# A change to a kernel

A Trainium2 kernel in Tile for eight cores. Each change is traced through the code before it is run; then its result is given, and at the end why.

## The inputs

From the reference program:

~~~python
D_MODEL = 2048
BATCH = 1
SEQ = 1024
DEPTH = 1
CTX_LEN = 256
GRID_W = 64
MIX_WIDTH = D_MODEL
M_WIDTH = MIX_WIDTH // 2
R_WIDTH = MIX_WIDTH - M_WIDTH
M_HEADS = 4
M_DV = M_WIDTH // M_HEADS
M_DQK = M_DV // 2
M_QK = M_HEADS * M_DQK
M_CHUNK = 64
R_BLOCKS = 16
R_BLOCK = R_WIDTH // R_BLOCKS
CONV_W = 4
CONV_PAD = (1, 2)
LRU_C = 8.0
EPS = 1e-6
IN_SIZES = (M_QK, M_QK, M_WIDTH, M_WIDTH, M_WIDTH, 4 * M_HEADS, R_WIDTH, R_WIDTH)
IN_WIDTH = sum(IN_SIZES)
IN_SPLITS = [int(s) for s in np.cumsum(IN_SIZES)[:-1]]
kernel_name = 'hymba_mlstm_rglru_prefix_dit'
_first_inputs = setup_float32
_narrow_inputs = setup_float32
~~~

The reference program's inputs, by name, type and shape, before any split over the cores:

~~~text
x: bfloat16 [1, 1024, 2048]
c: bfloat16 [1, 2048]
ctx: bfloat16 [1, 256, 2048]
c_ctx: bfloat16 [2048]
w_mod: bfloat16 [1, 2048, 6144]
b_mod: bfloat16 [1, 6144]
norm_g: bfloat16 [1, 2048]
w_in: bfloat16 [1, 2048, 6160]
b_gate: bfloat16 [1, 16]
conv_qk_w: bfloat16 [1, 4, 1024]
conv_qk_b: bfloat16 [1, 1024]
m_norm_g: bfloat16 [1, 1024]
conv_r_w: bfloat16 [1, 4, 1024]
conv_r_b: bfloat16 [1, 1024]
w_rg: bfloat16 [1, 2, 2, 16, 64, 64]
b_rg: bfloat16 [1, 2, 2, 1024]
lru_lambda: bfloat16 [1, 2, 1024]
w_out: bfloat16 [1, 2048, 2048]
final_g: bfloat16 [2048]
~~~

## The kernel

This version passes the check below. Parts that the changes do not touch are left out, as marked.

~~~python
from concourse import mybir
import concourse.bass as bass
from concourse.libnrt import PhysicalAddress, get_dma_mask_from_physical, logical_to_physical_core_id
import math
bf = mybir.dt.bfloat16
f32 = mybir.dt.float32
ACT = mybir.ActivationFunctionType
OP = mybir.AluOpType
GROUPS = [list(range(8))]
AXES = ("core_a", "core_b", "hbm")
EPS = 1e-6
def input_shard_spec():
    return {
        "ctx": (None, AXES, None),
        "conv_r_w": (None, None, AXES),
        "conv_r_b": (None, AXES),
        "w_rg": (None, None, None, AXES, None, None),
        "b_rg": (None, None, None, AXES),
        "lru_lambda": (None, None, AXES),
        "m_norm_g": (None, AXES),
    }
def kernel(tc, ins, outs):
    nc = tc.nc
    pid = nc.partition_id()
    head = pid // 2
    half = pid % 2
    V, S, G, T = nc.vector, nc.scalar, nc.gpsimd, nc.tensor
    with (
        tc.sbuf_pool(name="sb", bufs=1) as sb,
        tc.psum_pool(name="ps", bufs=8) as psp,
        tc.tile_pool(name="dr", bufs=1, space=bass.MemoryType.DRAM) as dr,
    ):
        def st(shape, dt=f32, name=None, tag=None, bufs=None):
            kw = {}
            if tag is not None:
                kw["tag"] = tag
            if bufs is not None:
                kw["bufs"] = bufs
            return sb.tile(shape, dt, name=name, **kw)
        def bank(name, dt=f32):
            return psp.tile([128, 512 if dt == f32 else 1024], dt, name=name, tag="b")
        def mm(out, lhsT, rhs, start, stop):
            T.matmul(out, lhsT, rhs, start=start, stop=stop, skip_group_check=True)
        def gate(tile_ap, src):
            G.tensor_copy(out=tile_ap, in_=src)
        onesf = st([128, 128], f32, "onesf")
        G.memset(onesf[:], 1.0)
        identf = st([128, 128], f32, "identf")
        G.affine_select(out=identf[:], in_=onesf[:], pattern=[[-1, 128]], compare_op=OP.is_equal, fill=0.0, base=0, channel_multiplier=1)
        ident = st([128, 128], bf, "ident")
        V.tensor_copy(out=ident[:], in_=identf[:])
        epst = st([128, 1], f32, "epst")
# ... lines 53 to 77 left out
        wrg = st([128, 16, 128], bf, "wrg", tag="wrg")
        def wload(t, c0, off, n=4):
            for i in range(n):
                m = 16 // n
                nc.sync.dma_start(out=t[:, i * m:(i + 1) * m, c0:c0 + 128], in_=win[:, i * m:(i + 1) * m, bass.ds(off, 128)])
# ... lines 83 to 87 left out
        G.affine_select(out=tri[:, 0, :], in_=onesf[:], pattern=[[1, 128]], compare_op=OP.is_ge, fill=0.0, base=0, channel_multiplier=-1)
        G.affine_select(out=tri[:, 1, :], in_=onesf[:], pattern=[[-1, 128]], compare_op=OP.is_ge, fill=0.0, base=0, channel_multiplier=1)
        trib = st([128, 2, 128], bf, "trib")
        G.tensor_copy(out=trib[:], in_=tri[:])
        LKC = math.log(0.25 * 128 ** -0.5)
# ... lines 93 to 95 left out
        S.activation(out=cth[:], in_=cc[:], func=ACT.Tanh, scale=0.5)
        cs = st([128, 16, 2], bf, "cs")
        V.scalar_tensor_tensor(out=cs[:].rearrange("p k v -> p v k"), in0=cth[:], scalar=1.0, in1=cc[:], op0=OP.add, op1=OP.mult)
# ... lines 99 to 105 left out
        V.tensor_copy(out=vta[:], in_=vpa[:, 0:64])
        bmod, ng = vta[:, 0:48], vta[:, 48:64]
        modl = st([128, 4, 2], f32, "modl")
        V.tensor_scalar(out=modl[:], in0=mps[:, 0:8].rearrange("p (g v) -> p g v", v=2), scalar1=0.5, scalar2=None, op0=OP.mult)
# ... lines 110 to 126 left out
        wrgd = st([128, 4, 128], bf, "wrgd")
# ... lines 128 to 135 left out
        fgh = st([128, 1024], bf, "fgh")
        nc.sync.dma_start(out=fgh[:], in_=ins["final_g"][bass.ds(half * 1024, 1024)].partition_broadcast(128))
        with tc.collective(replica_groups=GROUPS, shared_outs=[modg[:]], sems=1) as c:
            (r,) = c.sems
            c.remote_dma_broadcast_einops(modg[:], modl[:], remote_sem=r, repeat="R p g v -> S p R g v")
            c.wait_inc(r, 16, acquire=[modg[:]])
        mg = modg[:].rearrange("p r g v -> p (r g) v")
        s1 = st([128, 16, 2], f32, "s1")
        s2 = st([128, 16, 2], f32, "s2")
        V.tensor_tensor(out=s2[:], in0=mg[:, 0:16, :], in1=bmod[:, 0:16].unsqueeze(2).broadcast_to([128, 16, 2]), op=OP.add)
        V.tensor_tensor(out=s1[:], in0=mg[:, 16:32, :], in1=bmod[:, 16:32].unsqueeze(2).broadcast_to([128, 16, 2]), op=OP.add)
        V.scalar_tensor_tensor(out=s1[:], in0=s1[:], scalar=1.0, in1=ng.unsqueeze(2).broadcast_to([128, 16, 2]), op0=OP.add, op1=OP.mult)
# ... lines 148 to 150 left out
        S.activation(out=ssx[:, 2:3], in_=epst[:], func=ACT.Sqrt)
        S.activation(out=junk2[:], in_=cx[:], func=ACT.Square, accum_out=ssx[0:32, 1:2])
        S.activation(out=ssx[0:32, 3:4], in_=ssx[0:32, 1:2], func=ACT.Sqrt, scale=1.0 / 2048, bias=epst[0:32, :])
        S.activation(out=junk[:, 0:1024], in_=xo[:, 0:1024], func=ACT.Square, accum_out=ssx[:, 0:1])
        V.scalar_tensor_tensor(out=junk[:, 1024:2048], in0=xo[:, 1024:2048], scalar=1.0, in1=xo[:, 1024:2048], op0=OP.mult, op1=OP.mult, accum_out=ssx[:, 4:5])
        V.tensor_tensor(out=ssx[:, 5:6], in0=ssx[:, 0:1], in1=ssx[:, 4:5], op=OP.add)
        S.activation(out=ssx[:, 2:3], in_=ssx[:, 5:6], func=ACT.Sqrt, scale=1.0 / 2048, bias=epst[:])
        V.reciprocal(out=ssx[:, 2:3], in_=ssx[:, 2:3])
        V.reciprocal(out=ssx[0:32, 3:4], in_=ssx[0:32, 3:4])
        xn = st([128, 2048], bf, "xn", tag="xcv")
        cn = st([32, 2048], bf, "cn", tag="a1")
        V.tensor_scalar(out=xn[:], in0=xo[:], scalar1=ssx[:, 2:3], scalar2=None, op0=OP.mult)
        V.tensor_scalar(out=cn[:], in0=cx[:], scalar1=ssx[0:32, 3:4], scalar2=None, op0=OP.mult)
        hxs = [st([128, 4, 160], bf, f"hxs{i}", tag=("tr", "ti", "th", "a2")[i]) for i in range(4)]
        hx = [st([128, 8, 4, 160], bf, f"hx{i}", tag=f"hx{i}") for i in range(4)]
        tcp = bank("tcp", bf)
        for k in range(16):
            T.transpose(tcp[:, k * 32:(k + 1) * 32], cn[:, k * 128:(k + 1) * 128], ident[0:32, 0:32])
        for i in range(4):
            tp = bank(f"tp{i}", bf)
            for kk in range(4):
                k = i * 4 + kk
                T.transpose(tp[:, kk * 128:(kk + 1) * 128], xn[:, k * 128:(k + 1) * 128], ident[:])
            for kk in range(4):
                k = i * 4 + kk
                V.tensor_scalar(out=hxs[i][:, kk, 0:128], in0=tp[:, kk * 128:(kk + 1) * 128], scalar1=s1[:, k, 0:1], scalar2=s2[:, k, 0:1], op0=OP.mult, op1=OP.add)
                S.activation(out=hxs[i][:, kk, 128:160], in_=tcp[:, k * 32:(k + 1) * 32], func=ACT.Identity, scale=s1[:, k, 1:2], bias=s2[:, k, 1:2])
        gate(wqk[0:1, 0:1, 0:1], hxs[3][0:1, 3:4, 0:1])
        wload(wqk, 0, qoff, 2)
        hg = hxs[3][0:1, 3, 0:1]
        gate(vec[32:33, 0:1], hg)
        gate(wv[0:1, 0, 128:129], hg)
        V.tensor_copy(out=wv[:, :, 128:132], in_=wg16[:, :, bass.ds(head, 4, step=4)])
        bgs = st([128, 4], f32, "bgs")
        gate(bgs[0:1, 0:1], hg)
        V.tensor_copy(out=bgs[:], in_=bg16[:, bass.ds(head, 4, step=4)])
        gBs = st([128, 128], bf, "gBs")
        gate(gBs[0:1, 0:1], hg)
        V.tensor_scalar(out=gBs[:], in0=gB[:], scalar1=0.25, scalar2=None, op0=OP.mult)
        with tc.collective(replica_groups=GROUPS, shared_outs=[h[:] for h in hx], sems=4) as c:
            for i in range(4):
                c.remote_dma_broadcast_einops(hx[i][:], hxs[i][:], remote_sem=c.sems[i], repeat="R p k t -> S p R k t")
            for i in range(4):
                c.wait_inc(c.sems[i], 16, acquire=[hx[i][:]])
        hc = [st([128, 4, 8, 32], bf, f"hc{i}") for i in range(4)]
        for i in range(4):
            V.tensor_copy(out=hc[i][:].rearrange("p k r t -> p r k t"), in_=hx[i][:, :, :, 128:160])
        def lat(k, r0, nr):
            return hx[k // 4][:, r0:r0 + nr, k % 4, 0:128]
        def ctxk(k, r0, nr):
            return hc[k // 4][:, k % 4, r0:r0 + nr, :].rearrange("p a b -> p (a b)")
        vps = bank("vps", bf)
        T.transpose(vps[:, 0:64], vec[:], ident[0:64, 0:64])
        vt_ = st([128, 32], f32, "vecT")
        V.tensor_copy(out=vt_[:], in_=vps[:, 0:32])
        cw = {"q": vt_[:, 0:4], "r": vt_[:, 5:9]}
        cb = {"q": vt_[:, 4:5], "r": vt_[:, 9:10]}
        brg = vt_[:, 10:14]
        lam = vt_[:, 14:16]
# ... lines 210 to 215 left out
        V.tensor_scalar(out=hcb[:], in0=cb["q"], scalar1=0.5, scalar2=None, op0=OP.mult)
        hb = st([128, 4], f32, "hb")
        V.tensor_scalar(out=hb[:], in0=brg, scalar1=0.5, scalar2=None, op0=OP.mult)
# ... lines 219 to 236 left out
        for i in range(4):
# ... lines 238 to 240 left out
            S.copy(vt[:, i * 3:i * 3 + m, 0:128], pv[:, :, 0:128])
        def padded(name):
            lt = st([128, 1027], bf, name + "_l", tag="pl", bufs=2)
            ct = st([128, 259], bf, name + "_c", tag="pc", bufs=2)
            for t, n in ((lt, 1027), (ct, 259)):
                G.memset(t[:, 0:1], 0.0)
                G.memset(t[:, n - 2:n], 0.0)
            return lt, ct
        def conv(lt, ct, key):
            for src, s0, o, n in ((ct, 0, 0, 256), (lt, 0, 256, 512), (lt, 512, 768, 512)):
                p = bank(f"cv{key}{o}")
                for j in range(4):
                    mm(p[:, 0:n], dgw[key][:, j, :], src[:, s0 + j:s0 + j + n], start=(j == 0), stop=(j == 3))
                yield p[:, 0:n], o, n
# ... lines 255 to 260 left out
        qkp = [bank(f"qkp{h}") for h in range(3)]
        def pass2(h, k0, k1):
            for k in range(k0, k1):
                if h < 2:
                    mm(qkp[h][:], wqk[:, k, :], lat(k, h * 4, 4), start=(k == 0), stop=(k == 15))
                else:
                    mm(qkp[h][:, 0:256], wqk[:, k, :], ctxk(k, 0, 8), start=(k == 0), stop=(k == 15))
            if k1 == 16:
                if h < 2:
                    S.copy(lt[:, 1 + h * 512:513 + h * 512], qkp[h][:])
                else:
                    S.copy(ct[:, 1:257], qkp[h][:, 0:256])
# ... lines 273 to 275 left out
        V.tensor_copy(out=gfl[:, 20:22], in_=lam)
        V.tensor_copy(out=gi[:, 0, :], in_=ga[:, :, 0])
        V.tensor_copy(out=gi[:, 1, 0:2], in_=ga[:, 1::-1, 2])
        V.tensor_copy(out=gi[:, 1, 2:10], in_=ga[:, 9:1:-1, 2])
        V.tensor_copy(out=gf[:, 0, :], in_=ga[:, :, 1])
        V.tensor_copy(out=gf[:, 1, 0:2], in_=ga[:, 1::-1, 3])
        V.tensor_copy(out=gf[:, 1, 2:10], in_=ga[:, 9:1:-1, 3])
# ... lines 283 to 285 left out
        S.activation(out=e0[:], in_=gfl[:], func=ACT.Abs)
        S.activation(out=e0[:], in_=e0[:], func=ACT.Exp, scale=-1.0)
        S.activation(out=e1[:], in_=e0[:], func=ACT.Ln, bias=1.0)
        V.scalar_tensor_tensor(out=lf[:].rearrange("p a b -> p (a b)"), in0=gfl[:, 0:20], scalar=0.0, in1=e1[:, 0:20], op0=OP.min, op1=OP.subtract)
        sm = st([128, 12], f32, "sm")
        V.tensor_scalar(out=sm[:, 6:8], in0=lam, scalar1=-1.0, scalar2=0.0, op0=OP.mult, op1=OP.max)
        V.tensor_tensor(out=sm[:, 6:8], in0=sm[:, 6:8], in1=e1[:, 20:22], op=OP.add)
        V.tensor_scalar(out=sm[:, 8:10], in0=sm[:, 6:8], scalar1=-4.0, scalar2=None, op0=OP.mult)
        V.tensor_scalar(out=sm[:, 10:12], in0=sm[:, 6:8], scalar1=4.0, scalar2=None, op0=OP.mult)
# ... lines 295 to 301 left out
        V.tensor_copy(out=bt[:], in_=gp[:, 0:40].rearrange("p (x a b) -> p x a b", x=2, a=2))
        at = st([128, 2, 10], f32, "at")
        V.tensor_tensor(out=at[:], in0=gi[:], in1=bt[:, 0], op=OP.subtract)
# ... lines 305 to 308 left out
        A = st([10, 2, 128], f32, "A")
        V.tensor_tensor_scan(out=A[:, 0, :], data0=gp2[0:10, 0:128], data1=onesf[0:10, :], initial=-3.0e38, op0=OP.max, op1=OP.mult)
        V.tensor_tensor_scan(out=A[:, 1, ::-1], data0=gp2[0:10, 255:127:-1], data1=onesf[0:10, :], initial=-3.0e38, op0=OP.max, op1=OP.mult)
        dg = st([10, 2, 10], f32, "dg")
        V.tensor_scalar(out=dg[:, 0, :], in0=identf[0:10, 0:10], scalar1=A[:, 0, 127:128], scalar2=None, op0=OP.mult)
        V.tensor_scalar(out=dg[:, 1, :], in0=identf[0:10, 0:10], scalar1=A[:, 1, 0:1], scalar2=None, op0=OP.mult)
# ... lines 315 to 320 left out
        V.tensor_copy(out=al[:, 0], in_=gp3[:, 0:20].rearrange("p (a b) -> p a b", a=2))
        V.tensor_copy(out=al[:, 1], in_=gp3[:, 32:52].rearrange("p (a b) -> p a b", a=2))
        mp = st([128, 2, 11], f32, "mp")
        V.memset(mp[:, :, 0:1], 0.0)
        for d in range(2):
            V.tensor_tensor_scan(out=mp[:, d, 1:11], data0=al[:, 0, d, :], data1=bt[:, 1, d, :], initial=0.0, op0=OP.max, op1=OP.add)
        mpv = mp[:, :, 0:10]
        ex = st([128, 4, 2, 10], f32, "ex")
        mx = st([128, 2, 2, 10], f32, "mx")
        V.tensor_tensor(out=mx[:, 0], in0=mpv, in1=al[:, 1], op=OP.max)
        V.tensor_tensor(out=mx[:, 1], in0=mpv, in1=al[:, 0], op=OP.max)
        V.tensor_tensor(out=ex[:, 0], in0=mpv, in1=mx[:, 0], op=OP.subtract)
        V.scalar_tensor_tensor(out=ex[:, 1], in0=bt[:, 0], scalar=-1.0, in1=mx[:, 0], op0=OP.mult, op1=OP.subtract)
        V.scalar_tensor_tensor(out=ex[:, 2], in0=at[:], scalar=LKC, in1=mx[:, 1], op0=OP.add, op1=OP.subtract)
        V.tensor_tensor(out=ex[:, 3], in0=mpv, in1=mx[:, 1], op=OP.subtract)
        S.activation(out=ex[:], in_=ex[:], func=ACT.Exp)
        inter, enm, wgt, dec = (ex[:, i] for i in range(4))
        qx = st([128, 2, 10], f32, "qx")
        V.tensor_tensor(out=qx[:], in0=mpv, in1=at[:], op=OP.max)
        scr = dr.tile([10, 2, 128], f32, name="scr")
        nc.sync.dma_start(out=scr[:], in_=A[:])
        AB = st([128, 8, 2, 128], f32, "AB", tag="t8a")
        nc.sync.dma_start(out=AB[:], in_=scr[2:10].partition_broadcast(128))
        pass2(1, 6, 16)
        acc = st([128, 1280], bf, "qkacc", tag="qkacc")
        tt = st([128, 1280], bf, "qkt", tag="xo")
        for p, o, n in conv(lt, ct, "q"):
            V.tensor_scalar(out=acc[:, o:o + n], in0=p, scalar1=cb["q"], scalar2=None, op0=OP.add)
            S.activation(out=tt[:, o:o + n], in_=p, func=ACT.Tanh, scale=0.5, bias=hcb[:])
        qkl = st([128, 1280], bf, "qkl", tag="qb")
        V.scalar_tensor_tensor(out=qkl[:], in0=tt[:], scalar=1.0, in1=acc[:], op0=OP.add, op1=OP.mult)
        xcv = st([128, 1280], f32, "xcv", tag="xcv")
        for p, o, n in conv(xl, xc_, "r"):
            V.tensor_scalar(out=xcv[:, o:o + n], in0=p, scalar1=cb["r"], scalar2=None, op0=OP.add)
        xcb = st([128, 1280], bf, "xcb", tag="xcb")
        G.tensor_copy(out=xcb[:], in_=xcv[:])
        qkx = st([128, 2, 1280], bf, "qkx")
        with tc.collective(replica_groups=GROUPS, shared_outs=[qkx[:]], sems=2) as c:
            passed = c.remote_sem_update_broadcast(c.sems[1]).ins
            for arm in tc.SwitchCoreId([mybir.EngineType.Pool], n=128):
                rank = arm.logical % 8
                def phys(r):
                    return logical_to_physical_core_id(arm.logical - rank + r, arm.node_id_4, trn_type="TRN2")
                for r in (rank ^ 1, rank):
                    pa = PhysicalAddress.from_phys(phys(r), node_id=arm.node_id_4)
                    mask = get_dma_mask_from_physical(phys(rank), phys(r))
                    assert bin(mask).count("1") == 16
                    c.remote_dma(qkx[:, rank % 2, :], qkl[:], remote_sem=c.sems[0], pid=pa.pnc, routing_id=pa.rid, dma_engine_mask=mask)
            c.wait_inc(c.sems[0], 32, acquire=[qkx[:]], expected_ns=3000)
            c.wait_inc(c.sems[1], passed.remote_sem_inc(), acquire=[qkx[:]])
        qb, kb = qkx[:, 0, :], qkx[:, 1, :]
        xo2 = st([128, 2, 1024], bf, "xo2", tag="xo")
        for t in range(2):
            for j in range(8):
                nc.sync.dma_start(out=xo2[j * 16:(j + 1) * 16, t, :], in_=xv[bass.ds(head * 16 + t * 8 + j, 1), :, bass.ds(half * 1024, 1024)].rearrange("a r d -> (a r) d"))
        wo = [st([128, 4, 1024], bf, f"wo{i}", tag=f"wo{i}") for i in range(4)]
        for i in range(4):
            gate(wo[i][0:1, 0:1, 0:1], AB[0:1, 0, 0:1, 0:1])
            nc.sync.dma_start(out=wo[i][:], in_=wov[:, i * 4:(i + 1) * 4, bass.ds(half * 1024, 1024)])
        E = st([128, 2, 8, 128], bf, "E", tag="wxr")
        args = []
        for d in range(2):
            arg = st([128, 8, 128], f32, f"arg{d}", tag="t8b")
            args.append(arg)
            for j in range(8):
                V.tensor_scalar(out=arg[:, j, :], in0=AB[:, j, d, :], scalar1=qx[:, d, j + 2:j + 3], scalar2=at[:, d, j + 2:j + 3], op0=OP.max, op1=OP.subtract)
            S.activation(out=E[:, d], in_=arg[:], func=ACT.Exp, scale=-1.0, bias=lkc[:])
            V.tensor_tensor(out=E[:, d], in0=E[:, d], in1=trib[:, d].unsqueeze(1).broadcast_to([128, 8, 128]), op=OP.mult)
        w2 = st([128, 2, 1280], bf, "w2", tag="w2")
        aa, gg2, hs = [], [], []
        for d in range(2):
            rp = [bank(f"rp{d}{i}") for i in range(3)]
            ip = [bank(f"ip{d}{i}") for i in range(3)]
            tr = st([128, 1280], bf, f"tr{d}", tag="tr")
            ti = st([128, 1280], bf, f"ti{d}", tag="ti")
            for i in range(3):
                n0, n = i * 512, (512 if i < 2 else 256)
                mm(rp[i][:, 0:n], wrgd[:, d * 2, :], xcb[:, n0:n0 + n], start=True, stop=True)
                mm(ip[i][:, 0:n], wrgd[:, d * 2 + 1, :], xcb[:, n0:n0 + n], start=True, stop=True)
                S.activation(out=tr[:, n0:n0 + n], in_=rp[i][:, 0:n], func=ACT.Tanh, scale=0.5, bias=hb[:, d * 2:d * 2 + 1])
                S.activation(out=ti[:, n0:n0 + n], in_=ip[i][:, 0:n], func=ACT.Tanh, scale=0.5, bias=hb[:, d * 2 + 1:d * 2 + 2])
            c1, c1n = sm[:, 8 + d:9 + d], sm[:, 10 + d:11 + d]
            a = st([128, 1280], f32, f"a{d}", tag=f"a{d}" if d else "a")
            th = st([128, 1280], bf, f"th{d}", tag="th")
            S.activation(out=a[:], in_=tr[:], func=ACT.Exp, scale=c1, bias=c1)
            S.activation(out=th[:], in_=tr[:], func=ACT.Tanh, scale=c1n, bias=c1n)
            a2 = st([128, 1280], bf, f"a2{d}", tag="a2")
            G.tensor_tensor(out=a2[:], in0=a[:], in1=a[:], op=OP.mult)
            V.scalar_tensor_tensor(out=w2[:, d], in0=a2[:], scalar=1.0, in1=th[:], op0=OP.add, op1=OP.mult)
            g = st([128, 1280], bf, f"g{d}", tag=f"g{d}" if d else "g")
            V.scalar_tensor_tensor(out=g[:], in0=ti[:], scalar=1.0, in1=xcv[:], op0=OP.add, op1=OP.mult)
            aa.append(a)
            gg2.append(g)
        kT = st([128, 10, 128], bf, "kT", tag="wk")
        for i in range(2):
            kp = bank(f"kT{i}", bf)
            for n in range(5):
                T.transpose(kp[:, n * 128:(n + 1) * 128], kb[:, (i * 5 + n) * 128:(i * 5 + n + 1) * 128], ident[:])
            S.copy(kT[:, i * 5:(i + 1) * 5, :], kp[:, 0:640].rearrange("p (a b) -> p a b", b=128))
# ... lines 420 to 422 left out
        for d in range(2):
            for j in range(9):
                V.tensor_scalar(out=Vw[d][:, j, :], in0=vt[:, nat[d][j], :], scalar1=wgt[:, d, j:j + 1], scalar2=None, op0=OP.mult)
        P = st([128, 2, 8, 128], bf, "P", tag="t8b")
        for i in range(2):
            sp = bank(f"sp{i}")
            for c in range(4):
                n = 2 + i * 4 + c
                mm(sp[:, c * 128:(c + 1) * 128], kb[:, n * 128:(n + 1) * 128], qb[:, n * 128:(n + 1) * 128], start=(c == 0), stop=True)
            spv = sp[:].rearrange("p (a b) -> p a b", b=128)
            V.tensor_tensor(out=P[:, 0, i * 4:(i + 1) * 4, :], in0=spv, in1=E[:, 0, i * 4:(i + 1) * 4, :], op=OP.mult)
            e1v = E[:, 1, 7 - i * 4::-1, :] if i else E[:, 1, 7:3:-1, :]
            V.tensor_tensor(out=P[:, 1, i * 4:(i + 1) * 4, :], in0=spv, in1=e1v, op=OP.mult)
        tot = st([128, 2, 8, 129], f32, "tot", tag="t8a")
        Cs = st([128, 2, 2, 129], f32, "Cs")
        Cb = st([128, 2, 8, 129], bf, "Cb", tag="wv")
        for b3 in range(3):
            ups = []
            for d in range(2):
                up = bank(f"up{d}{b3}")
                for x3 in range(3):
                    j = b3 * 3 + x3
                    mm(up[:, x3 * 129:(x3 + 1) * 129], kT[:, nat[d][j], :], Vw[d][:, j, :], start=(x3 == 0), stop=True)
                ups.append(up)
            for x3 in range(3):
                j = b3 * 3 + x3
                for d in range(2):
                    u = ups[d][:, x3 * 129:(x3 + 1) * 129]
                    if j == 0:
                        V.tensor_copy(out=Cs[:, 0, d, :], in_=u)
                    else:
                        V.scalar_tensor_tensor(out=Cs[:, j % 2, d, :], in0=Cs[:, 1 - j % 2, d, :], scalar=dec[:, d, j:j + 1], in1=u, op0=OP.mult, op1=OP.add)
                if j >= 1:
                    S.copy(Cb[:, :, j - 1, :], Cs[:, j % 2])
        Gt = st([128, 8, 128], bf, "Gt")
        for c2 in range(4):
            p = bank(f"ozp{c2}")
            for cc2 in range(2):
                for k in range(16):
                    mm(p[:, cc2 * 256:(cc2 + 1) * 256], lat(k, c2 * 2 + cc2, 1).rearrange("p a b -> p (a b)"), woz[:, k, :], start=(cc2 == 0 and k == 0), stop=(k == 15))
            pv = p[:].rearrange("p (a x b) -> p a x b", a=2, x=2)
            toz = st([128, 2, 2, 128], bf, f"toz{c2}", tag="toz")
            S.activation(out=toz[:], in_=pv, func=ACT.Tanh, scale=0.5)
            gg = st([128, 2, 128], bf, f"gg{c2}", tag="gg", bufs=2)
            V.scalar_tensor_tensor(out=gg[:], in0=toz[:, :, 1, :], scalar=1.0, in1=pv[:, :, 1, :], op0=OP.add, op1=OP.mult)
            V.scalar_tensor_tensor(out=gg[:], in0=toz[:, :, 0, :], scalar=1.0, in1=gg[:], op0=OP.add, op1=OP.mult)
            G.tensor_tensor(out=Gt[:, c2 * 2:c2 * 2 + 2, :], in0=gg[:], in1=gBs[:].unsqueeze(1).broadcast_to([128, 2, 128]), op=OP.mult)
        for d in range(2):
            for b3 in range(3):
                m = 3 if b3 < 2 else 2
                ia, ie = bank(f"ia{d}{b3}"), bank(f"ie{d}{b3}")
                for x3 in range(m):
                    c = b3 * 3 + x3
                    n = c + 2
                    j = n if d == 0 else 11 - n
                    mm(ia[:, x3 * 129:(x3 + 1) * 129], P[:, d, c, :], vt[:, n, :], start=(x3 == 0), stop=True)
                    mm(ie[:, x3 * 129:(x3 + 1) * 129], qb[:, n * 128:(n + 1) * 128], Cb[:, d, j - 2, :], start=(x3 == 0), stop=True)
                for x3 in range(m):
                    c = b3 * 3 + x3
                    n = c + 2
                    j = n if d == 0 else 11 - n
                    S.activation(out=tot[:, d, c, :], in_=ie[:, x3 * 129:(x3 + 1) * 129], func=ACT.Copy, scale=inter[:, d, j:j + 1])
                V.tensor_tensor(out=tot[:, d, b3 * 3:b3 * 3 + m, :], in0=tot[:, d, b3 * 3:b3 * 3 + m, :], in1=ia[:, 0:m * 129].rearrange("p (a b) -> p a b", b=129), op=OP.add)
        den = st([128, 2, 8], f32, "den")
        S.activation(out=den[:], in_=tot[:, :, :, 128], func=ACT.Abs)
        V.tensor_tensor(out=den[:, 0], in0=den[:, 0], in1=enm[:, 0, 2:10], op=OP.max)
        V.tensor_tensor(out=den[:, 1], in0=den[:, 1], in1=enm[:, 1, 9:1:-1], op=OP.max)
        V.reciprocal(out=den[:], in_=den[:])
        hh = tot[:, 0, :, 0:128]
        ssl = st([128, 8], f32, "ssl")
        hjunk = st([128, 128], bf, "hjunk")
        ym = [st([128, 4, 2, 128], bf, f"ym{t}", tag=f"ym{t}") for t in range(2)]
        for c in [0, 2, 4, 6, 1, 3, 5, 7]:
            V.tensor_scalar(out=hh[:, c, :], in0=hh[:, c, :], scalar1=den[:, 0, c:c + 1], scalar2=None, op0=OP.mult)
            V.scalar_tensor_tensor(out=hh[:, c, :], in0=tot[:, 1, c, 0:128], scalar=den[:, 1, c:c + 1], in1=hh[:, c, :], op0=OP.mult, op1=OP.add)
            S.activation(out=hjunk[:], in_=hh[:, c, :], func=ACT.Square, accum_out=ssl[:, c:c + 1])
        ss2 = st([128, 4, 2, 2], f32, "ss2")
        for x in range(2):
            V.tensor_copy(out=ss2[:, :, x, :], in_=ssl[:].rearrange("p (g t) -> p g t", t=2))
        for t in range(2):
            V.tensor_tensor(out=ym[t][:, :, 0, :], in0=hh[:, t::2, :], in1=Gt[:, t::2, :], op=OP.mult)
            V.tensor_copy(out=ym[t][:, :, 1, :], in_=ym[t][:, :, 0, :])
        ymR = [st([128, 8, 128], bf, f"ymR{t}", tag=("qkacc", "qb")[t]) for t in range(2)]
        ssR = st([128, 8, 2], f32, "ssR")
        with tc.collective(replica_groups=GROUPS, shared_outs=[z[:] for z in (*ymR, ssR)], sems=3) as c:
            c.remote_dma_broadcast_einops(ssR[:], ss2[:].rearrange("p g x t -> p (g x) t"), remote_sem=c.sems[2], rearrange="R p S t -> S p R t")
            for t in range(2):
                c.remote_dma_broadcast_einops(ymR[t][:], ym[t][:].rearrange("p g x f -> p (g x) f"), remote_sem=c.sems[t], rearrange="R p S f -> S p R f")
            c.wait_inc(c.sems[2], 16, acquire=[ssR[:]])
            for t in range(2):
                c.wait_inc(c.sems[t], 16, acquire=[ymR[t][:]])
        wmg = st([128, 16, 256], bf, "wmg", tag="woz")
        nc.sync.dma_start(out=wmg[:], in_=wmv[:, :, bass.ds(pid * 256 + 4096, 256)])
        csr = st([128, 16, 128], bf, "csr", tag="wk")
        G.tensor_copy(out=csr[:], in_=cs[:, :, 0:1].broadcast_to([128, 16, 128]))
        gtp = bank("gtp")
        for k in range(16):
            mm(gtp[:, 0:256], csr[:, k, :], wmg[:, k, :], start=(k == 0), stop=(k == 15))
        gtl = st([128, 256], bf, "gtl")
        V.scalar_tensor_tensor(out=gtl[:], in0=gtp[:, 0:256], scalar=0.5, in1=bgt[:], op0=OP.mult, op1=OP.add)
        gtB = st([128, 8, 256], bf, "gtB", tag="woz")
        with tc.collective(replica_groups=GROUPS, shared_outs=[gtB[:]], sems=1) as c:
            (r,) = c.sems
            c.remote_dma_broadcast_einops(gtB[:], gtl[:], remote_sem=r, repeat="R p f -> S p R f")
            c.wait_inc(r, 16, acquire=[gtB[:]])
        S.activation(out=w2[:], in_=w2[:], func=ACT.Sqrt, scale=0.25)
        for d in range(2):
# ... lines 530 to 534 left out
            else:
                h = st([128, 1280], f32, "h1", tag="xcv")
                V.tensor_tensor_scan(out=h[:, 255::-1], data0=a[:, 255::-1], data1=g[:, 255::-1], initial=0.0, op0=OP.mult, op1=OP.add)
                V.tensor_tensor_scan(out=h[:, 1279:255:-1], data0=a[:, 1279:255:-1], data1=g[:, 1279:255:-1], initial=h[:, 0:1], op0=OP.mult, op1=OP.add)
        G.tensor_tensor(out=h0[:, 256:1280], in0=h0[:, 256:1280], in1=h[:, 256:1280], op=OP.add)
        yr = st([128, 4, 2, 256], bf, "yr", tag="wk")
        hv = h0[:, 256:1280].rearrange("p (r w) -> p w r", w=64)
        for h in range(2):
            p = bank(f"rgp{h}")
            for k in range(16):
                mm(p[:], wrg[:, k, :], lat(k, h * 4, 4), start=(k == 0), stop=(k == 15))
            trg = st([128, 512], bf, f"trg{h}", tag="trg")
            S.activation(out=trg[:], in_=p[:], func=ACT.Tanh, scale=0.5)
            if h == 1:
                pre = st([128, 1], f32, "pre")
                S.activation(out=pre[:], in_=trg[:, 0:1], func=ACT.Sqrt, scale=0.0, bias=epst[:])
            t1 = st([128, 512], f32, f"t1{h}", tag="g")
            V.scalar_tensor_tensor(out=t1[:], in0=trg[:], scalar=1.0, in1=p[:], op0=OP.add, op1=OP.mult)
# ... lines 553 to 555 left out
            G.tensor_copy(out=yr[:, h * 2:(h + 1) * 2, 1, :], in_=yr[:, h * 2:(h + 1) * 2, 0, :])
        yrR = st([128, 8, 256], bf, "yrR", tag="wv")
        with tc.collective(replica_groups=GROUPS, shared_outs=[yrR[:]], sems=1) as c:
            (r,) = c.sems
            c.remote_dma_broadcast_einops(yrR[:], yr[:].rearrange("p g h f -> p (g h) f"), remote_sem=r, rearrange="R p S f -> S p R f")
            c.wait_inc(r, 16, acquire=[yrR[:]])
        opb = [[bank(f"op{t}{n}") for n in range(2)] for t in range(2)]
        ssg = [st([128, 8], f32, f"ssg{t}") for t in range(2)]
        zz = [[st([128, 8, 512], bf, f"zz{t}{n}", tag=f"hx{t * 2 + n}") for n in range(2)] for t in range(2)]
        ov = outs[0][0].rearrange("(r w) d -> r w d", w=64)
        with tc.collective(replica_groups=GROUPS, shared_outs=[z[:] for z in (*ssg, *zz[0], *zz[1])], sems=6) as c:
            rh = st([128, 2, 4], f32, "rh")
            sv = ssR[:].rearrange("p (h x) t -> p t h x", x=2)
            V.tensor_tensor(out=rh[:], in0=sv[:, :, :, 0], in1=sv[:, :, :, 1], op=OP.add)
            rhf = rh[:].rearrange("p t h -> p (t h)")
            V.tensor_scalar(out=rhf, in0=rhf, scalar1=1.0 / 256, scalar2=EPS, op0=OP.mult, op1=OP.add)
            S.activation(out=rhf, in_=rhf, func=ACT.Sqrt)
            V.reciprocal(out=rhf, in_=rhf)
            junk = st([128, 1024], bf, "junk3", tag="t8b")
            fs = st([128, 2, 6], f32, "fs")
            zl = st([128, 2, 2, 512], bf, "zl", tag="wk")
            for t in range(2):
                ymS = st([128, 8, 128], bf, f"ymS{t}", tag=f"ym{t}")
                for h in range(4):
                    V.tensor_scalar(out=ymS[:, h * 2:h * 2 + 2, :], in0=ymR[t][:, h * 2:h * 2 + 2, :], scalar1=rh[:, t, h:h + 1], scalar2=None, op0=OP.mult)
                yp = bank(f"yp{t}", bf)
                for i in range(8):
                    T.transpose(yp[:, i * 128:(i + 1) * 128], ymS[:, i, :], ident[:])
                ymT = st([128, 8, 128], bf, f"ymT{t}", tag=("wxr", "wrg")[t])
                V.tensor_copy(out=ymT[:, 0:4, :], in_=yp[:, 0:512].rearrange("p (a b) -> p a b", b=128))
                S.copy(ymT[:, 4:8, :], yp[:, 512:1024].rearrange("p (a b) -> p a b", b=128))
                for n in range(2):
                    for i in range(8):
                        mm(opb[t][n][:], ymT[:, i, :], wo[i // 4][:, i % 4, n * 512:(n + 1) * 512], start=(i == 0), stop=False)
            gtv = gtB[:].rearrange("p a b -> p (a b)")
            for t in range(2):
                x1s = []
                for n in range(2):
                    for i in range(8):
                        mm(opb[t][n][:], yrR[:, i, t * 128:(t + 1) * 128], wo[2 + i // 4][:, i % 4, n * 512:(n + 1) * 512], start=False, stop=(i == 7))
                    sl = slice(n * 512, (n + 1) * 512)
                    x1 = st([128, 512], f32, f"x1{t}{n}", tag=("xcv", "a1", "w2", "xcv")[t * 2 + n])
                    x1s.append(x1)
                    V.tensor_tensor(out=x1[:], in0=opb[t][n][:], in1=gtv[:, bass.ds(half * 1024 + n * 512, 512)], op=OP.mult)
                    V.tensor_tensor(out=x1[:], in0=x1[:], in1=xo2[:, t, sl], op=OP.add)
                    S.activation(out=junk[:, sl], in_=x1[:], func=ACT.Square, accum_out=fs[:, t, n:n + 1])
                V.tensor_tensor(out=fs[:, t, 2:3], in0=fs[:, t, 0:1], in1=fs[:, t, 1:2], op=OP.add)
                c.remote_dma_broadcast_einops(ssg[t][:], fs[:, t, 2:3], remote_sem=c.sems[t], repeat="R p f -> S p (R f)")
                c.wait_inc(c.sems[t], 16, acquire=[ssg[t][:]])
                V.tensor_tensor(out=fs[:, t, 3:4], in0=ssg[t][:, bass.ds(head * 2, 1)], in1=ssg[t][:, bass.ds(head * 2 + 1, 1)], op=OP.add)
                S.activation(out=fs[:, t, 4:5], in_=fs[:, t, 3:4], func=ACT.Sqrt, scale=1.0 / 2048, bias=epst[:])
                V.reciprocal(out=fs[:, t, 5:6], in_=fs[:, t, 4:5])
                for n in range(2):
                    sl = slice(n * 512, (n + 1) * 512)
                    V.scalar_tensor_tensor(out=zl[:, t, n, :], in0=x1s[n][:], scalar=fs[:, t, 5:6], in1=fgh[:, sl], op0=OP.mult, op1=OP.mult)
                for arm in tc.SwitchCoreId([mybir.EngineType.Pool], n=128):
                    rank = arm.logical % 8
                    def phys(r):
                        return logical_to_physical_core_id(arm.logical - rank + r, arm.node_id_4, trn_type="TRN2")
                    pa = PhysicalAddress.from_phys(phys(0), node_id=arm.node_id_4)
                    masks = [get_dma_mask_from_physical(phys(r), phys(0)) for r in range(8)]
                    for n in range(2):
                        c.remote_dma(zz[t][n][:, rank, :], zl[:, t, n, :], remote_sem=c.sems[2 + t * 2 + n], pid=pa.pnc, routing_id=pa.rid, dma_engine_mask=masks[rank])
                    if rank == 0:
                        for n in range(2):
                            c.wait_inc(c.sems[2 + t * 2 + n], sum(bin(m).count("1") for m in masks), acquire=[zz[t][n][:]])
        with tc.If(pid == 0):
            for t in range(2):
                for n in range(2):
                    for j in range(8):
                        (nc.sync if j % 2 else nc.scalar).dma_start(
                            out=ov[:, t * 8 + j::16].rearrange("r g (x n f) -> r g x n f", x=2, n=2)[:, :, :, n],
                            in_=zz[t][n][j * 16:(j + 1) * 16].rearrange("p (g x) f -> p g x f", x=2))
~~~

## The check

Each version is built for the chip and then run in the instruction-level simulator with its race detector on. The run must end, and the outputs must be finite and agree with the reference within bounds. A version can fail by a data race, a semaphore race, a deadlock, NaN or inf, wrong values, a read of memory that it has not written, or a refusal by the build. The simulator fills memory that was never written with NaN and refuses most reads of bytes that still belong to an earlier tile. Tile gives a tile its slot at its first write; tiles of one tag take their slots in the order in which the code first writes them, while other ready work may be reordered; a deadlock over slots is found when the kernel is built.

## Change 1, to the kernel above

~~~diff
--- before.py
+++ after.py
@@ -178,6 +178,8 @@
         gate(wqk[0:1, 0:1, 0:1], hxs[3][0:1, 3:4, 0:1])
         wload(wqk, 0, qoff, 2)
         hg = hxs[3][0:1, 3, 0:1]
+        pre0 = st([128, 1], f32, "pre0")
+        S.activation(out=pre0[:], in_=hxs[3][:, 3, 128:129], func=ACT.Exp, scale=0.0)
         gate(vec[32:33, 0:1], hg)
         gate(wv[0:1, 0, 128:129], hg)
         V.tensor_copy(out=wv[:, :, 128:132], in_=wg16[:, :, bass.ds(head, 4, step=4)])
@@ -344,14 +346,14 @@
         pass2(1, 6, 16)
         acc = st([128, 1280], bf, "qkacc", tag="qkacc")
         tt = st([128, 1280], bf, "qkt", tag="xo")
+        qkl = st([128, 1280], bf, "qkl", tag="qb")
         for p, o, n in conv(lt, ct, "q"):
             V.tensor_scalar(out=acc[:, o:o + n], in0=p, scalar1=cb["q"], scalar2=None, op0=OP.add)
             S.activation(out=tt[:, o:o + n], in_=p, func=ACT.Tanh, scale=0.5, bias=hcb[:])
-        qkl = st([128, 1280], bf, "qkl", tag="qb")
-        V.scalar_tensor_tensor(out=qkl[:], in0=tt[:], scalar=1.0, in1=acc[:], op0=OP.add, op1=OP.mult)
+            V.scalar_tensor_tensor(out=qkl[:, o:o + n], in0=tt[:, o:o + n], scalar=1.0, in1=acc[:, o:o + n], op0=OP.add, op1=OP.mult)
         xcv = st([128, 1280], f32, "xcv", tag="xcv")
         for p, o, n in conv(xl, xc_, "r"):
-            V.tensor_scalar(out=xcv[:, o:o + n], in0=p, scalar1=cb["r"], scalar2=None, op0=OP.add)
+            S.activation(out=xcv[:, o:o + n], in_=p, func=ACT.Identity, bias=cb["r"])
         xcb = st([128, 1280], bf, "xcb", tag="xcb")
         G.tensor_copy(out=xcb[:], in_=xcv[:])
         qkx = st([128, 2, 1280], bf, "qkx")
@@ -380,37 +382,12 @@
         E = st([128, 2, 8, 128], bf, "E", tag="wxr")
         args = []
         for d in range(2):
-            arg = st([128, 8, 128], f32, f"arg{d}", tag="t8b")
+            arg = st([128, 8, 128], f32, f"arg{d}", tag=("t8b", "a1")[d])
             args.append(arg)
             for j in range(8):
-                V.tensor_scalar(out=arg[:, j, :], in0=AB[:, j, d, :], scalar1=qx[:, d, j + 2:j + 3], scalar2=at[:, d, j + 2:j + 3], op0=OP.max, op1=OP.subtract)
+                (V, G)[d].tensor_scalar(out=arg[:, j, :], in0=AB[:, j, d, :], scalar1=qx[:, d, j + 2:j + 3], scalar2=at[:, d, j + 2:j + 3], op0=OP.max, op1=OP.subtract)
             S.activation(out=E[:, d], in_=arg[:], func=ACT.Exp, scale=-1.0, bias=lkc[:])
-            V.tensor_tensor(out=E[:, d], in0=E[:, d], in1=trib[:, d].unsqueeze(1).broadcast_to([128, 8, 128]), op=OP.mult)
-        w2 = st([128, 2, 1280], bf, "w2", tag="w2")
-        aa, gg2, hs = [], [], []
-        for d in range(2):
-            rp = [bank(f"rp{d}{i}") for i in range(3)]
-            ip = [bank(f"ip{d}{i}") for i in range(3)]
-            tr = st([128, 1280], bf, f"tr{d}", tag="tr")
-            ti = st([128, 1280], bf, f"ti{d}", tag="ti")
-            for i in range(3):
-                n0, n = i * 512, (512 if i < 2 else 256)
-                mm(rp[i][:, 0:n], wrgd[:, d * 2, :], xcb[:, n0:n0 + n], start=True, stop=True)
-                mm(ip[i][:, 0:n], wrgd[:, d * 2 + 1, :], xcb[:, n0:n0 + n], start=True, stop=True)
-                S.activation(out=tr[:, n0:n0 + n], in_=rp[i][:, 0:n], func=ACT.Tanh, scale=0.5, bias=hb[:, d * 2:d * 2 + 1])
-                S.activation(out=ti[:, n0:n0 + n], in_=ip[i][:, 0:n], func=ACT.Tanh, scale=0.5, bias=hb[:, d * 2 + 1:d * 2 + 2])
-            c1, c1n = sm[:, 8 + d:9 + d], sm[:, 10 + d:11 + d]
-            a = st([128, 1280], f32, f"a{d}", tag=f"a{d}" if d else "a")
-            th = st([128, 1280], bf, f"th{d}", tag="th")
-            S.activation(out=a[:], in_=tr[:], func=ACT.Exp, scale=c1, bias=c1)
-            S.activation(out=th[:], in_=tr[:], func=ACT.Tanh, scale=c1n, bias=c1n)
-            a2 = st([128, 1280], bf, f"a2{d}", tag="a2")
-            G.tensor_tensor(out=a2[:], in0=a[:], in1=a[:], op=OP.mult)
-            V.scalar_tensor_tensor(out=w2[:, d], in0=a2[:], scalar=1.0, in1=th[:], op0=OP.add, op1=OP.mult)
-            g = st([128, 1280], bf, f"g{d}", tag=f"g{d}" if d else "g")
-            V.scalar_tensor_tensor(out=g[:], in0=ti[:], scalar=1.0, in1=xcv[:], op0=OP.add, op1=OP.mult)
-            aa.append(a)
-            gg2.append(g)
+            (V, G)[d].tensor_tensor(out=E[:, d], in0=E[:, d], in1=trib[:, d].unsqueeze(1).broadcast_to([128, 8, 128]), op=OP.mult)
         kT = st([128, 10, 128], bf, "kT", tag="wk")
         for i in range(2):
             kp = bank(f"kT{i}", bf)
@@ -455,7 +432,7 @@
                 if j >= 1:
                     S.copy(Cb[:, :, j - 1, :], Cs[:, j % 2])
         Gt = st([128, 8, 128], bf, "Gt")
-        for c2 in range(4):
+        def oz_chunk(c2):
             p = bank(f"ozp{c2}")
             for cc2 in range(2):
                 for k in range(16):
@@ -467,6 +444,35 @@
             V.scalar_tensor_tensor(out=gg[:], in0=toz[:, :, 1, :], scalar=1.0, in1=pv[:, :, 1, :], op0=OP.add, op1=OP.mult)
             V.scalar_tensor_tensor(out=gg[:], in0=toz[:, :, 0, :], scalar=1.0, in1=gg[:], op0=OP.add, op1=OP.mult)
             G.tensor_tensor(out=Gt[:, c2 * 2:c2 * 2 + 2, :], in0=gg[:], in1=gBs[:].unsqueeze(1).broadcast_to([128, 2, 128]), op=OP.mult)
+        w2 = st([128, 2, 1280], bf, "w2", tag="w2")
+        aa, gg2, hs = [], [], []
+        for d in range(2):
+            rp = [bank(f"rp{d}{i}") for i in range(3)]
+            ip = [bank(f"ip{d}{i}") for i in range(3)]
+            tr = st([128, 1280], bf, f"tr{d}", tag="tr")
+            ti = st([128, 1280], bf, f"ti{d}", tag="ti")
+            for i in range(3):
+                n0, n = i * 512, (512 if i < 2 else 256)
+                mm(rp[i][:, 0:n], wrgd[:, d * 2, :], xcb[:, n0:n0 + n], start=True, stop=True)
+                mm(ip[i][:, 0:n], wrgd[:, d * 2 + 1, :], xcb[:, n0:n0 + n], start=True, stop=True)
+                S.activation(out=tr[:, n0:n0 + n], in_=rp[i][:, 0:n], func=ACT.Tanh, scale=0.5, bias=hb[:, d * 2:d * 2 + 1])
+                S.activation(out=ti[:, n0:n0 + n], in_=ip[i][:, 0:n], func=ACT.Tanh, scale=0.5, bias=hb[:, d * 2 + 1:d * 2 + 2])
+            c1, c1n = sm[:, 8 + d:9 + d], sm[:, 10 + d:11 + d]
+            a = st([128, 1280], f32, f"a{d}", tag=f"a{d}" if d else "a")
+            th = st([128, 1280], bf, f"th{d}", tag="th")
+            S.activation(out=a[:], in_=tr[:], func=ACT.Exp, scale=c1, bias=c1)
+            S.activation(out=th[:], in_=tr[:], func=ACT.Tanh, scale=c1n, bias=c1n)
+            a2 = st([128, 1280], bf, f"a2{d}", tag="a2")
+            G.tensor_tensor(out=a2[:], in0=a[:], in1=a[:], op=OP.mult)
+            V.scalar_tensor_tensor(out=w2[:, d], in0=a2[:], scalar=1.0, in1=th[:], op0=OP.add, op1=OP.mult)
+            g = st([128, 1280], bf, f"g{d}", tag=f"g{d}" if d else "g")
+            V.tensor_scalar(out=ti[:], in0=ti[:], scalar1=1.0, scalar2=None, op0=OP.add)
+            V.tensor_tensor(out=g[:], in0=ti[:], in1=xcb[:], op=OP.mult)
+            oz_chunk(d)
+            aa.append(a)
+            gg2.append(g)
+        oz_chunk(2)
+        oz_chunk(3)
         for d in range(2):
             for b3 in range(3):
                 m = 3 if b3 < 2 else 2
@@ -492,8 +498,11 @@
         ssl = st([128, 8], f32, "ssl")
         hjunk = st([128, 128], bf, "hjunk")
         ym = [st([128, 4, 2, 128], bf, f"ym{t}", tag=f"ym{t}") for t in range(2)]
-        for c in [0, 2, 4, 6, 1, 3, 5, 7]:
-            V.tensor_scalar(out=hh[:, c, :], in0=hh[:, c, :], scalar1=den[:, 0, c:c + 1], scalar2=None, op0=OP.mult)
+        for c in range(8):
+            if c % 2:
+                S.activation(out=hh[:, c, :], in_=hh[:, c, :], func=ACT.Copy, scale=den[:, 0, c:c + 1])
+            else:
+                V.tensor_scalar(out=hh[:, c, :], in0=hh[:, c, :], scalar1=den[:, 0, c:c + 1], scalar2=None, op0=OP.mult)
             V.scalar_tensor_tensor(out=hh[:, c, :], in0=tot[:, 1, c, 0:128], scalar=den[:, 1, c:c + 1], in1=hh[:, c, :], op0=OP.mult, op1=OP.add)
             S.activation(out=hjunk[:], in_=hh[:, c, :], func=ACT.Square, accum_out=ssl[:, c:c + 1])
         ss2 = st([128, 4, 2, 2], f32, "ss2")
@@ -560,10 +569,9 @@
             c.remote_dma_broadcast_einops(yrR[:], yr[:].rearrange("p g h f -> p (g h) f"), remote_sem=r, rearrange="R p S f -> S p R f")
             c.wait_inc(r, 16, acquire=[yrR[:]])
         opb = [[bank(f"op{t}{n}") for n in range(2)] for t in range(2)]
-        ssg = [st([128, 8], f32, f"ssg{t}") for t in range(2)]
-        zz = [[st([128, 8, 512], bf, f"zz{t}{n}", tag=f"hx{t * 2 + n}") for n in range(2)] for t in range(2)]
+        zz = [[st([128, 4, 1026], bf, f"zz{t}{q}", tag=f"hx{t * 2 + q}") for q in range(2)] for t in range(2)]
         ov = outs[0][0].rearrange("(r w) d -> r w d", w=64)
-        with tc.collective(replica_groups=GROUPS, shared_outs=[z[:] for z in (*ssg, *zz[0], *zz[1])], sems=6) as c:
+        with tc.collective(replica_groups=GROUPS, shared_outs=[z[:] for z in (*zz[0], *zz[1])], sems=4) as c:
             rh = st([128, 2, 4], f32, "rh")
             sv = ssR[:].rearrange("p (h x) t -> p t h x", x=2)
             V.tensor_tensor(out=rh[:], in0=sv[:, :, :, 0], in1=sv[:, :, :, 1], op=OP.add)
@@ -572,8 +580,8 @@
             S.activation(out=rhf, in_=rhf, func=ACT.Sqrt)
             V.reciprocal(out=rhf, in_=rhf)
             junk = st([128, 1024], bf, "junk3", tag="t8b")
-            fs = st([128, 2, 6], f32, "fs")
-            zl = st([128, 2, 2, 512], bf, "zl", tag="wk")
+            gtv = gtB[:].rearrange("p a b -> p (a b)")
+            ymTs = []
             for t in range(2):
                 ymS = st([128, 8, 128], bf, f"ymS{t}", tag=f"ym{t}")
                 for h in range(4):
@@ -584,30 +592,39 @@
                 ymT = st([128, 8, 128], bf, f"ymT{t}", tag=("wxr", "wrg")[t])
                 V.tensor_copy(out=ymT[:, 0:4, :], in_=yp[:, 0:512].rearrange("p (a b) -> p a b", b=128))
                 S.copy(ymT[:, 4:8, :], yp[:, 512:1024].rearrange("p (a b) -> p a b", b=128))
+                ymTs.append(ymT)
+            for t in range(2):
+                for part in range(2):
+                    for n in range(2):
+                        for i in range(8):
+                            l = yrR[:, i, t * 128:(t + 1) * 128] if part else ymTs[t][:, i, :]
+                            mm(opb[t][n][:], l, wo[part * 2 + i // 4][:, i % 4, n * 512:(n + 1) * 512], start=(part == 0 and i == 0), stop=(part == 1 and i == 7))
+            rs = st([128, 2, 3, 4], f32, "rs")
+            def finish(t):
+                with tc.If(pid == 0):
+                    for q in range(2):
+                        V.tensor_tensor(out=rs[:, t, 0, q * 2:q * 2 + 2], in0=zz[t][q][:, 0::2, 1024:1026].bitcast(f32).rearrange("p g o -> p (g o)"), in1=zz[t][q][:, 1::2, 1024:1026].bitcast(f32).rearrange("p g o -> p (g o)"), op=OP.add)
+                    S.activation(out=rs[:, t, 1], in_=rs[:, t, 0], func=ACT.Sqrt, scale=1.0 / 2048, bias=epst[:])
+                    V.reciprocal(out=rs[:, t, 2], in_=rs[:, t, 1])
+                    for g in range(4):
+                        for x in range(2):
+                            pc = zz[t][g // 2][:, g % 2 * 2 + x, 0:1024]
+                            V.tensor_scalar(out=pc, in0=pc, scalar1=rs[:, t, 2, g:g + 1], scalar2=None, op0=OP.mult)
+                            (nc.sync if x else nc.scalar).dma_start(
+                                out=ov[:, g * 16 + t * 8:g * 16 + t * 8 + 8, x * 1024:(x + 1) * 1024].rearrange("r j d -> j r d"), in_=pc)
+            fs = st([128, 2, 2], f32, "fs")
+            for t in range(2):
+                if t == 1:
+                    finish(0)
+                zl = st([128, 1026], bf, f"zl{t}", tag=("wk", "xcb")[t])
                 for n in range(2):
-                    for i in range(8):
-                        mm(opb[t][n][:], ymT[:, i, :], wo[i // 4][:, i % 4, n * 512:(n + 1) * 512], start=(i == 0), stop=False)
-            gtv = gtB[:].rearrange("p a b -> p (a b)")
-            for t in range(2):
-                x1s = []
-                for n in range(2):
-                    for i in range(8):
-                        mm(opb[t][n][:], yrR[:, i, t * 128:(t + 1) * 128], wo[2 + i // 4][:, i % 4, n * 512:(n + 1) * 512], start=False, stop=(i == 7))
                     sl = slice(n * 512, (n + 1) * 512)
                     x1 = st([128, 512], f32, f"x1{t}{n}", tag=("xcv", "a1", "w2", "xcv")[t * 2 + n])
-                    x1s.append(x1)
                     V.tensor_tensor(out=x1[:], in0=opb[t][n][:], in1=gtv[:, bass.ds(half * 1024 + n * 512, 512)], op=OP.mult)
                     V.tensor_tensor(out=x1[:], in0=x1[:], in1=xo2[:, t, sl], op=OP.add)
                     S.activation(out=junk[:, sl], in_=x1[:], func=ACT.Square, accum_out=fs[:, t, n:n + 1])
-                V.tensor_tensor(out=fs[:, t, 2:3], in0=fs[:, t, 0:1], in1=fs[:, t, 1:2], op=OP.add)
-                c.remote_dma_broadcast_einops(ssg[t][:], fs[:, t, 2:3], remote_sem=c.sems[t], repeat="R p f -> S p (R f)")
-                c.wait_inc(c.sems[t], 16, acquire=[ssg[t][:]])
-                V.tensor_tensor(out=fs[:, t, 3:4], in0=ssg[t][:, bass.ds(head * 2, 1)], in1=ssg[t][:, bass.ds(head * 2 + 1, 1)], op=OP.add)
-                S.activation(out=fs[:, t, 4:5], in_=fs[:, t, 3:4], func=ACT.Sqrt, scale=1.0 / 2048, bias=epst[:])
-                V.reciprocal(out=fs[:, t, 5:6], in_=fs[:, t, 4:5])
-                for n in range(2):
-                    sl = slice(n * 512, (n + 1) * 512)
-                    V.scalar_tensor_tensor(out=zl[:, t, n, :], in0=x1s[n][:], scalar=fs[:, t, 5:6], in1=fgh[:, sl], op0=OP.mult, op1=OP.mult)
+                    V.tensor_tensor(out=zl[:, sl], in0=x1[:], in1=fgh[:, sl], op=OP.mult)
+                V.tensor_tensor(out=zl[:, 1024:1026].bitcast(f32), in0=fs[:, t, 0:1], in1=fs[:, t, 1:2], op=OP.add)
                 for arm in tc.SwitchCoreId([mybir.EngineType.Pool], n=128):
                     rank = arm.logical % 8
                     def phys(r):
@@ -615,14 +632,9 @@
                     pa = PhysicalAddress.from_phys(phys(0), node_id=arm.node_id_4)
                     masks = [get_dma_mask_from_physical(phys(r), phys(0)) for r in range(8)]
                     for n in range(2):
-                        c.remote_dma(zz[t][n][:, rank, :], zl[:, t, n, :], remote_sem=c.sems[2 + t * 2 + n], pid=pa.pnc, routing_id=pa.rid, dma_engine_mask=masks[rank])
+                        sl = slice(n * 512, n * 512 + 512 + 2 * n)
+                        c.remote_dma(zz[t][rank // 4][:, rank % 4, sl], zl[:, sl], remote_sem=c.sems[t * 2 + rank // 4], pid=pa.pnc, routing_id=pa.rid, dma_engine_mask=masks[rank])
                     if rank == 0:
-                        for n in range(2):
-                            c.wait_inc(c.sems[2 + t * 2 + n], sum(bin(m).count("1") for m in masks), acquire=[zz[t][n][:]])
-        with tc.If(pid == 0):
-            for t in range(2):
-                for n in range(2):
-                    for j in range(8):
-                        (nc.sync if j % 2 else nc.scalar).dma_start(
-                            out=ov[:, t * 8 + j::16].rearrange("r g (x n f) -> r g x n f", x=2, n=2)[:, :, :, n],
-                            in_=zz[t][n][j * 16:(j + 1) * 16].rearrange("p (g x) f -> p g x f", x=2))
+                        for q in range(2):
+                            c.wait_inc(c.sems[t * 2 + q], 2 * sum(bin(m).count("1") for m in masks[q * 4:q * 4 + 4]), acquire=[zz[t][q][:]])
+            finish(1)
~~~

### Trace

1. Hunks in order.
 - `pre0` [128,1] f32: an Exp with `scale=0.0` from `hxs[3]`.
 - `qkl` (tag "qb") is written per conv piece. `xcv` is written by ScalarE Identity with bias `cb["r"]`.
 - `arg1` goes to tag "a1"; d=1 mask work goes to GpSimd. The rp/ip block moves below the `Cs`/`Cb` loop.
 - The oz loop becomes `oz_chunk`, called between gate directions. `g` is built from `ti` and `xcb`.
 - The `hh` loop alternates VectorE and ScalarE.
 - `zz[t][q]` is [128,4,1026]; `ssg` goes and sems fall from 6 to 4.
 - The output matmuls are regrouped as t, part, n, i. `rs` and `finish` are new; `zl{t}` uses tags "wk" and "xcb".
 - The sends carry 512 and 514 columns; normalisation and stores move to core 0 inside the collective.

2. `pre0`: is its input written? Column 128 of `hxs[3][:, 3]` comes from the `S.activation(out=hxs[i][:, kk, 128:160]` at kk=3, traced earlier on the same engine. Exp(0·x) is 1 for finite x, and nothing printed reads `pre0`. Closed by that write.

3. Conv pieces are (o,n) = (0,256), (256,512), (768,512); their union is 0..1279, so `qkl` is whole before `c.remote_dma(qkx[...], qkl[:]`. In each trip `acc` and `tt` of that piece are written before the product reads them. The bias `vt_[:, 9:10]` is f32 per partition, the same addend as before. ScalarE may read PSUM.

4. Tag "a1": `cn` (4096 B), `arg1` (8·128·4 = 4096 B), `a1` (1280·4 = 5120 B), then `x101` (2048 B). The slot stays 5120 B. Could `a1` wait for `arg1` in a cycle? `arg1` is last read by `S.activation(out=E[:, d], in_=arg[:]`, which needs only AB, qx, at and lkc; `a1` is written far later. No cycle. On "t8b", `P` follows `arg0` alone.

5. The GpSimd operands `AB`, `qx`, `at`, `arg1`, `E` and `trib` are all SBUF, so the Trainium skill's ban on PSUM for GpSimd is not touched. Scalars are [128,1] f32. The Pool product reads `E[:, 1]` after the Exp that wrote it; Tile places the wait, and `P`'s read of `E` waits for Pool likewise.

6. Moved block: `w2`, `tr`, `ti`, `th`, `a2`, `a`, `g` are first written after `tot`/`Cs`/`Cb`. Does anything between read them? The block from `kT` through `Cb` reads E, vt, kb, qb, wgt and dec only. The `w2` Sqrt and the scans come later. PSUM for d=0: six banks rp00, ip00, rp01, ip01, rp02, ip02, each drained by a Tanh, then `ozp0`; d=1 the same, then `ozp1`, `ozp2`, `ozp3`. Every holder has a reader already traced, so 8 slots rotate. All four chunks precede `wmg` (tag "woz") and the `Gt` read in `ym`.

7. `g`: `ti` becomes ti+1 in place, then times `xcb`, the bf16 copy of `xcv`. This is one extra rounding. `xcv` loses its late reader, which only frees that slot sooner for the "xcv" tile `h1`. Lines 530 to 534 are left out and pick `a` and `g`; the lists `aa` and `gg2` still get one entry per direction.

8. `hh` loop, c=0, 1, 7: c=0 scales on V, c=1 and 7 on S with `scale=den[:, 0, c:c + 1]`; V then adds the other direction and S squares into `ssl[:, c]`. Each slice depends only on itself. Values stand.

9. Matmuls: for t=0, part 0, n=0, `start` at i=0 on bank op00; n=1 on op01; part 1 continues with `start=False` and `stop` at i=7. Does a `start` wipe another open group? Each `opb[t][n]` is its own bank, and a first matmul clears only its own bank. yp0 and yp1 plus four opb banks are six. `ymT1` uses "wrg", last read by the rgp matmuls, already traced.

10. Sends: `sl` is 0:512 for n=0 and 512:1026 for n=1, so each rank's 1026 columns land. Rank 0 goes to zz[t][0] row 0, rank 5 to zz[t][1] row 1, rank 7 to row 3. Semaphore `t*2 + rank//4` receives two DMAs from each of four ranks, and the wait is `2 * sum(... masks[q*4:q*4+4])`: with 16-bit masks, 2·64 = 128. Only the full total satisfies it, used once per semaphore; indices 0..3 fit `sems=4`. Size: 4·1026·2 = 8208 B in an "hx" slot of 8·4·160·2 = 10240 B.

11. Carried sum: `zl[:, 1024:1026].bitcast(f32)` starts at byte 2048. In `zz` a row is 2052 B; row 1's sum is at 2052+2048 = 4100, divisible by 4, and the step of two rows is 4104 B. Shapes are [128,2,2] bf16 to [128,2,1] f32 to [128,2]. Rows 0+1 of q give head 2q, rows 2+3 head 2q+1: the same pairing as `head*2`, `head*2+1`. `rs` is written at 0, then 1, then 2 before each read.

12. `finish(0)` on core 0: are the bytes present? `c.wait_inc(... acquire=[zz[t][q][:]])` precedes it in the rank 0 arm. Could it lock up? Core 0 waits for t=0 sends, which the other cores make without needing anything from core 0's `finish`; t=1 then proceeds. The in-place `V.tensor_scalar(out=pc, in0=pc` follows both arrivals, and no rank writes that slice again. The store reads `pc` after it.

13. Store mapping: partition p = j·16+r. The destination `rearrange("r j d -> j r d")` iterates j, r, d at w = g·16+t·8+j, matching the old `t * 8 + j::16` at entry g. Does the builder accept [8,16,1024] against [128,1024]? Both hold 131072 elements in the same order, with partitions in dim 0 on SBUF; the Trainium skill does not say whether differing ranks are refused. This stays as a residual risk.

14. Tags for `zl`: `zl0` (2052 B) follows `yr` in "wk" (4096 B); `zl1` follows `xcb` (2560 B), last read by `g`. x1 tags xcv, a1, w2, xcv: `x111` takes the slot of `x100`, whose last reads are t=0's `zl` product and Square, both traced before. `zl` columns 0:1024 and 1024:1026 are all written before the send.

15. Weighing: no ordering, count or arithmetic fault was found. The riskiest new access is core 0's read and in-place scaling of `zz` inside the collective, closed by the per-q `wait_inc` for the full sum. The remaining doubt is a build refusal over the differing DMA ranks or an `If` inside the collective. The forecast is a pass.

Verdict before the run: it passes the check (chance of passing: 75 in 100).

### Result

The version produced NaN or inf.

~~~text
concourse.bass_interp.WorkerFailure: Worker process crashed during simulation: 1 (exit code 1), 2 (exit code 1), 3 (exit code 1), 4 (exit code 1), 5 (exit code 1), 6 (exit code 1), 7 (exit code 1)
Worker 1 raised bass_rust.NonfiniteError: zl0_1788 has 1 nan elements, 0.0015199416342412452%
(The other workers' errors are in this exception's `raised`, and on stderr.)
~~~

## Trying a fix

Worker 1's message counts one NaN in `zl0`, 0.00152 per cent: one of 128·514 = 65792 elements, exactly the view `zl[:, 512:1026]` that the n=1 `c.remote_dma` reads. The other workers' messages are not shown. Columns 1024:1026 hold the float32 sum written through `.bitcast(f32)`. The send reads its halves as bf16, and 254 of 65536 low-half patterns are bf16 NaNs, though the sum is finite. The change set this off by appending the sum to a bf16 send. The repair here is to read those bytes as whole float32 words. Viewing both ends of the send as float32 keeps bytes and counts; each other word has a finite bf16 as its high half. The same line serves both t and n. `finish` already reads the sums as float32 and touches only 0:1024 as bf16.

~~~diff
--- before.py
+++ after.py
@@ -634,5 +634,5 @@
                     for n in range(2):
                         sl = slice(n * 512, n * 512 + 512 + 2 * n)
-                        c.remote_dma(zz[t][rank // 4][:, rank % 4, sl], zl[:, sl], remote_sem=c.sems[t * 2 + rank // 4], pid=pa.pnc, routing_id=pa.rid, dma_engine_mask=masks[rank])
+                        c.remote_dma(zz[t][rank // 4][:, rank % 4, sl].bitcast(f32), zl[:, sl].bitcast(f32), remote_sem=c.sems[t * 2 + rank // 4], pid=pa.pnc, routing_id=pa.rid, dma_engine_mask=masks[rank])
                     if rank == 0:
                         for q in range(2):
~~~

The sends become 256 and 257 float32 words, starting at even bf16 columns in `zl` and in every 1026-column row of `zz`, so alignment holds. No word is a NaN while the products and sums are finite. Semaphore totals and tile sizes do not change. The new risk is that a remote send refuses a bitcast view; the first run also ended before `finish` on core 0 was shown to give right values. A pass is likelier than not. Chance of passing: 78 in 100.

The patched version passed the check.

The pass confirms that the float32 view of both ends ends the refusal, and that `finish` and the stores agree with the reference; it was not run on a chip. The patch only quiets the check: the same bytes go to the same places, on the same semaphores. It gives up nothing of the change and adds no order. No other printed send carries float32 bits in a bf16 tile.

## Why change 1 failed

The rule comes from the message and the stated check: a `remote_dma` send is tested in the dtype of its operand, so a NaN on the way fails even where the last reader casts back.

Before the change the sum travelled by itself from float32 `fs` into float32 `ssg`, and `zl` carried only bf16 products.

On a chip a same-dtype copy would move the bytes and the matching `bitcast(f32)` would restore the sum, so only the checker objects.

The trace in hindsight. Step 11 went wrong. It took "`zl[:, 1024:1026].bitcast(f32)` starts at byte 2048" and checked alignment, row steps and head pairing, then closed. It never asked what the send in between sees. Step 10 had already noted that the 512:1026 slice is sent, and step 14 that columns 1024:1026 are written; neither asked whether they are finite as bf16. Step 15 then called core 0's read of `zz` the riskiest new access, while the fault lay in the send before it.

Two smaller slips did not cause the failure. Step 6 has the moved block written after `tot`, but `tot` is only declared there and is first written in the later `ia`/`ie` loop; its list of reads also omits `ident`. Step 7 counts one extra rounding for `g`, but there are two: `xcb` is rounded to bf16, and so is `ti` + 1, which is stored back into the bf16 tile `ti`.

The printed code showed the fault: `zl` is declared `bf`, and the send operand `zl[:, sl]` has no cast. With 128 partitions, two `t` and eight cores there are 2048 lower halves, so a NaN was nearly sure if the bits are spread evenly.

The recounted sizes, tags and semaphore total of 128 (for 16-bit masks) stand. The store's shape and the `If`, doubted in steps 13 and 15, are unchanged in the patched version, which built and passed, so neither was refused and neither was the fault.

To carry over. When a change packs f32 bits into a bf16 tile through a bitcast, check each instruction and send that reads the tile as bf16: in most such reads the simulator tests those halves for NaN even when the last reader casts back.
